# A change to a kernel

A Trainium2 kernel in Tile. Each change is traced through the code before it is run; then its result is given, and at the end why.

## The inputs

From the reference program:

~~~python
D_MODEL = 1024
BATCH = 1
SEQ = 512
DEPTH = 2
N_MIXERS = 2
N_MLA = (DEPTH + 1) // 2
N_HGRN = DEPTH // 2
MLA_HEADS = 8
MLA_Q_LORA = 512
MLA_KV_LORA = 256
MLA_NOPE = 128
MLA_ROPE = 64
MLA_V = 128
ROPE_BASE = 10000.0
ATTN_BLOCK = 128
HGRN_HEADS = 8
HGRN_DK = D_MODEL // HGRN_HEADS
HGRN_DV = D_MODEL // HGRN_HEADS
HGRN_CHUNK = 32
D_FF = 4 * D_MODEL
EPS = 1e-6
DEPTH_2 = 1
HEAD_DIM = 64
DSA_HEADS = 16
DSA_KV_DIM = 64
IDX_HEADS = 8
IDX_DIM = 32
DSA_TOPK = 256
NSA_HEADS = 16
NSA_KV_HEADS = 2
NSA_GROUP = NSA_HEADS // NSA_KV_HEADS
CMP_BLOCK = 32
CMP_STRIDE = 16
SEL_BLOCK = 64
SEL_TOPN = 4
WINDOW = 512
SSD_INNER = 2 * D_MODEL
SSD_HEAD_DIM = 64
SSD_HEADS = SSD_INNER // SSD_HEAD_DIM
SSD_GROUPS = 4
SSD_HPG = SSD_HEADS // SSD_GROUPS
SSD_STATE = 128
SSD_CONV_DIM = SSD_INNER + 2 * SSD_GROUPS * SSD_STATE
CONV_WIDTH = 4
SSD_CHUNK = 128
D_FF_2 = 4 * D_MODEL
Q_BLOCK = 128
NEG = -1e30
D_IN = sum(IN_SPLITS)
_drawn_inputs = setup_inputs
def setup_inputs(seed=0):
    out = dict(first_inputs(seed))
    for name, value in second_inputs(seed + 1).items():
        if name != "x":
            out[name + "_2"] = value
    return out
def setup_inputs(seed=0):
    import zlib
    import numpy as np
    out = dict(_drawn_inputs(seed))
    spreads = {}
    factors = {'hgrn_lb_logits': 8.0,
     'norm1_g_2': 6.174,
     'dsa_q_norm_2': 8.0,
     'dsa_k_norm_2': 8.0,
     'nsa_q_norm_2': 8.0,
     'nsa_k_norm_2': 8.0,
     'nsa_cmp_pos_2': 8.0,
     'ssd_conv_b_2': 8.0,
     'ssd_d_2': 8.0,
     'ssd_norm_g_2': 8.0,
     'norm2_g_2': 4.874}
    for name, (base, spread) in spreads.items():
        noise = np.random.default_rng([zlib.crc32(name.encode()), seed]).standard_normal(out[name].shape)
        drawn = base * np.exp(spread * noise) if base else spread * noise
        out[name] = jnp.asarray(drawn.astype(out[name].dtype))
    for name, factor in factors.items():
        out[name] = (out[name] * factor).astype(out[name].dtype)
    return out
~~~

## The kernel

This version passes the check below. Parts that the changes do not touch are left out, as marked.

~~~python
import math
from contextlib import ExitStack, nullcontext
import numpy as np
import concourse.bass as bass
import concourse.tile as tile
from concourse import mybir
from concourse._compat import with_exitstack
from concourse.masks import make_identity
F32 = mybir.dt.float32
F32R = mybir.dt.float32r
I32 = mybir.dt.int32
U32 = mybir.dt.uint32
# ... lines 13 to 16 left out
S, D, NT, KD = 512, 1024, 4, 8
DFF = 4096
EPS = 1e-6
# ... lines 20 to 25 left out
class Kern:
# ... lines 27 to 36 left out
        self.late = []
# ... lines 38 to 72 left out
    def sbank(self):
        return self.ss.tile([128, 512], F32, name="psc", tag="ss")
# ... lines 75 to 86 left out
    def mm3(self, p, ah, al, bh, bl, start, stop):
        mm = self.nc.tensor.matmul
        mm(p, ah, bh, start=start, stop=False)
        mm(p, ah, bl, start=False, stop=False)
        mm(p, al, bh, start=False, stop=stop)
    def split_ps(self, h, l, src):
        self.nc.scalar.copy(h, src)
        self.nc.vector.tensor_sub(l, src, h)
    def silu2(self, dst, src, t):
        self.nc.scalar.activation(t, src, AF.Tanh, scale=0.5)
        self.nc.vector.scalar_tensor_tensor(dst, t, 1.0, src, op0=ALU.add, op1=ALU.mult)
    def rsqrt(self, ss, n, k=1, eps=EPS):
        nc = self.nc
        P = ss.shape[0]
        x = self.small(k, "rx")[:P]
        y = self.small(k, "ry")[:P]
        t = self.small(k, "rt")[:P]
        nc.vector.tensor_scalar(x, ss, 1.0 / n, eps, op0=ALU.mult, op1=ALU.add)
        nc.vector.tensor_scalar(y.bitcast(I32), x.bitcast(I32), -0.5, float(0x5F3759DF), op0=ALU.mult, op1=ALU.add)
        nc.vector.tensor_scalar(x, x, -0.5, None, op0=ALU.mult)
        for _ in range(3):
            if k == 1:
                nc.vector.scalar_tensor_tensor(t, y, x, y, op0=ALU.mult, op1=ALU.mult)
            else:
                nc.vector.tensor_mul(t, y, y)
                nc.vector.tensor_mul(t, t, x)
            nc.vector.scalar_tensor_tensor(y, t, 1.5, y, op0=ALU.add, op1=ALU.mult)
        return y
# ... lines 115 to 153 left out
    def dense_a(self, W, cols, X, nk, evac, halves=False, fill=False):
        nc = self.nc
        Wv = W.rearrange("(k p) n -> p k n", p=128)
        wr, wc = (self.fwr, self.fwc) if fill else (self.wr, self.wc)
        per = max(1, (1024 if fill else 2048) // (nk * 128))
        i = 0
        wait = []
        while i < len(cols):
            g = 1
            while g < per and i + g < len(cols) and cols[i + g][0] == cols[i + g - 1][0] + 128:
                g += 1
            c0 = cols[i][0]
            last = cols[i + g - 1][1]
            with self.soon(fill):
                r = self.raw(Wv[:, :, c0:c0 + (g - 1) * 128 + last], wr)
            for j in range(g):
                m = cols[i + j][1]
                with self.soon(fill):
                    w = self.chunk(r[:, :, j * 128:j * 128 + m], wc, early=halves and i + j < EA)
                p = self.bank()
                def products(a, b, p=p, w=w, m=m):
                    for k in range(nk):
                        self.mm3(p[:m, a:b], w[:, 0, k], w[:, 1, k], X(k, 0)[:, a:b], X(k, 1)[:, a:b],
                                 k == 0, k == nk - 1)
                def rest(n, p=p, m=m, products=products):
                    products(256, 512)
                    evac(n, p[:m])
                if halves:
                    products(0, 256)
                    wait.append(lambda n=i + j, rest=rest: rest(n))
                    continue
                products(0, 512)
                with self.soon(fill):
                    evac(i + j, p[:m])
            i += g
        if halves:
            self.finish_late()
            for f in wait:
                f()
# ... lines 193 to 195 left out
        self.late = []
# ... lines 197 to 226 left out
        for tb in range(NT):
            evac(tb, ps[tb][:, :n])
    def section(self, W, k0, X, nk, evac, bridge=None, pools=(None, None)):
# ... lines 230 to 267 left out
        for _ in self.section(*args, **kw):
# ... lines 269 to 271 left out
        for tb in range(NT):
# ... lines 273 to 277 left out
        for tb in range(NT):
# ... lines 279 to 281 left out
        for tb in range(NT):
# ... lines 283 to 288 left out
        for tb in range(NT):
# ... lines 290 to 312 left out
        for tb in range(NT):
# ... lines 314 to 332 left out
    def bridge(self, st, acc, g_out, g_in, alloc=None, xn=None):
# ... lines 334 to 342 left out
        sums, xt, todo = {}, [], []
# ... lines 344 to 352 left out
        def half(tb, c):
# ... lines 354 to 365 left out
            def second():
                if acc is not None:
                    for c_ in range(2):
                        f = slice(c_ * 512, c_ * 512 + 512)
                        nc.vector.scalar_tensor_tensor(h[:, f], a[:, f], r1, h[:, f], op0=ALU.mult, op1=ALU.add)
                        if g_in is not None:
                            square(tb, c_, h)
                if g_in is not None:
                    r = total(tb)
                    for c_ in range(2):
                        f = slice(c_ * 512, c_ * 512 + 512)
                        nc.vector.scalar_tensor_tensor(x[:, f], h[:, f], r, g2[:, f], op0=ALU.mult, op1=ALU.mult)
# ... lines 378 to 388 left out
    def mlp(self, X, w1, w2, g_out, g_next, alloc=None):
# ... lines 390 to 415 left out
    def softmax(self, pool, score, mask, gate=None):
# ... lines 417 to 419 left out
        for b in range(4):
            W = 128 * (b + 1)
            p = pool.tile([128, W], F32, name=f"p{b}", tag=f"p{b}", bufs=self.pbufs)
            ps = self.sbank()
            score(b, ps[:, :W], W)
            nc.vector.tensor_tensor_reduce(out=p, in0=ps[:, :W], in1=mask(b, W), scale=1.0, scalar=BIG, op0=ALU.add,
# ... lines 426 to 428 left out
            if gate is not None:
                nc.vector.tensor_scalar(p, p, rc[:, b:b + 1], gate[:, b:b + 1], op0=ALU.mult, op1=ALU.mult)
# ... lines 431 to 434 left out
    def pv(self, pool, p, v, po, start, stop):
        nc = self.nc
        for kb in range(4):
            W = 512 - 128 * kb
# ... lines 439 to 443 left out
            self.split_ps(pT[:, 0, :W], pT[:, 1, :W], t[:, :W])
            self.mm3(po[:, kb * 128:], v(kb, 0), v(kb, 1), pT[:, 0, :W], pT[:, 1, :W],
                     start and kb == 0, stop and kb == 3)
    def pv2(self, pool, p, v, po, start, stop):
        nc = self.nc
        for kb in range(4):
            W = 512 - 128 * kb
# ... lines 451 to 455 left out
            self.split_ps(pT[:, 0, :W], pT[:, 1, :W], t[:, :W])
# ... lines 457 to 467 left out
    def rope_tables(self, pool, tmp, positions):
# ... lines 469 to 476 left out
        for tb in range(NT):
# ... lines 478 to 481 left out
        for tb in range(NT):
# ... lines 483 to 485 left out
        nc.vector.tensor_scalar(kk, ang, 1.0 / (2 * math.pi), magic, op0=ALU.mult, op1=ALU.add)
# ... lines 487 to 490 left out
        for c in (c1, c2, c3):
            nc.vector.scalar_tensor_tensor(ang, kk, -c, ang, op0=ALU.mult, op1=ALU.add)
# ... lines 493 to 497 left out
        nc.vector.tensor_scalar(ang, ang, -1.0, math.pi / 2, op0=ALU.mult, op1=ALU.add)
        nc.scalar.activation(tab[:, :, :32], ang, AF.Sin)
        return tab
    def rope(self, pool, src, n, tab, tb):
# ... lines 502 to 504 left out
        cos = tab[:, tb, None, :32].to_broadcast([128, n, 32])
        sin = tab[:, tb, None, 32:].to_broadcast([128, n, 32])
# ... lines 507 to 513 left out
    def mla(self, X, g_next):
# ... lines 515 to 518 left out
        with ExitStack() as st:
# ... lines 520 to 523 left out
            win = A["mla_w_in"][0].rearrange("(k p) n -> p k n", p=128)
# ... lines 525 to 529 left out
            def norm_lat(p, n, g, dst, tb):
                r = self.rsqrt(self.sumsq(p, n), n)
# ... lines 532 to 534 left out
            self.dense_b(lambda a, b: win[:, a:b, 0:512], X, KD, 512,
                         lambda tb, p: norm_lat(p, 512, gq, lambda a, b, hl: cq[hl], tb))
            gkv = self.gain(A["mla_kv_norm"][0], 256)
            def evac_kv(tb, p):
# ... lines 539 to 548 left out
                ts = slice(tb * 128, tb * 128 + 128)
                nc.scalar.copy(krr[:, ts], t[:, :128])
                nc.vector.tensor_copy(krl[:, ts], t[:64, 128:256])
            self.dense_b(lambda a, b: win[:, a:b, 512:832], X, KD, 320, evac_kv)
# ... lines 553 to 558 left out
            for sec in range(2):
# ... lines 560 to 564 left out
                for tb in range(NT):
                    t = slice(tb * 128, tb * 128 + 128)
                    for k in range(4):
                        self.mm3(ps[tb][:, :256], CQ(k, 0)[:, t], CQ(k, 1)[:, t], w[:, 0, k], w[:, 1, k], k == 0, k == 3)
# ... lines 569 to 574 left out
                for tb in range(NT):
                    t = slice(tb * 128, tb * 128 + 128)
                    p = self.bank()
                    for k in range(2):
                        self.mm3(p, CKV(k, 0)[:, t], CKV(k, 1)[:, t], w[:, 0, k], w[:, 1, k], k == 0, k == 1)
                    self.split_ps(v[0][:, tb], v[1][:, tb], p)
# ... lines 581 to 584 left out
                for i in range(4):
# ... lines 586 to 590 left out
                    for k in range(4):
                        self.mm3(p, wq[:, 0, k, i % 2], wq[:, 1, k, i % 2], CQ(k, 0), CQ(k, 1), k == 0, k == 3)
                    self.split_ps(qn[:, 0], qn[:, 1], p)
                    p = self.bank()
                    for k in range(2):
                        self.mm3(p, wk[:, 0, k, i], wk[:, 1, k, i], CKV(k, 0), CKV(k, 1), k == 0, k == 1)
# ... lines 597 to 604 left out
                    def score(b, ps, W):
                        q = slice(b * 128, b * 128 + 128)
                        self.mm3(ps, qn[:, 0, q], qn[:, 1, q], kn[:, 0, :W], kn[:, 1, :W], True, False)
# ... lines 608 to 612 left out
                    self.split_ps(oT[0][:, i], oT[1][:, i], po)
# ... lines 614 to 620 left out
    def hgrn(self, X, g_next):
# ... lines 622 to 624 left out
        with ExitStack() as st:
            w2 = lambda name, tag, bufs, dt=F32, n=S: pl.tile([128, n], dt, name=name, tag=tag, bufs=bufs)
            self.spill_h()
            pl = self.pool("hgp", 1, st)
            win = A["hgrn_w_in"][0]
            winv = win.rearrange("(k p) n -> p k n", p=128)
# ... lines 631 to 637 left out
            nc.scalar.activation(lg, lg, AF.Exp)
            nc.vector.tensor_add(ls, lg[:, 0], lg[:, 1])
            nc.vector.reciprocal(ls, ls)
            for i in range(2):
                nc.vector.tensor_mul(lg[:, i], lg[:, i], ls)
            nc.vector.tensor_add(lb, lg[:, 0], lg[:, 1])
            nc.vector.tensor_sub(lb, lb, lg[:, 0])
            nc.vector.tensor_scalar(oml, lb, -1.0, 1.0, op0=ALU.mult, op1=ALU.add)
# ... lines 646 to 652 stand in the diff
            bdm = pl.tile([128, 4, 4, C], F32, name="bdm")
            nc.gpsimd.memset(bdm, 1.0)
            nc.gpsimd.affine_select(bdm, bdm, pattern=[[0, 4], [C, 4], [1, C]], compare_op=ALU.is_ge, fill=0.0,
                                    base=0, channel_multiplier=-1)
            am = pl.tile([128, S], F32, name="am")
            nc.gpsimd.memset(am, 0.0)
            ones = pl.tile([128, 1], F32, name="ones")
            nc.gpsimd.memset(ones, 1.0)
# ... lines 661 to 663 left out
            self.dense_b(lambda a, b: winv[:, a:b, 2048:2560], X, KD, 512,
                         lambda tb, p: self.split_ps(vs[0][0][:, tb], vs[0][1][:, tb], p))
            def values():
                vs[1] = new_v()
                for c in range(2):
                    r = self.raw(winv[:, :, 2560 + c * 256:2816 + c * 256])
                    ws = [self.chunk(r[:, k:k + 4]) for k in (0, 4)]
                    for tb in range(NT):
                        t = slice(tb * 128, tb * 128 + 128)
                        f = slice(c * 256, c * 256 + 256)
                        p = self.bank()[:, :256]
                        for k in range(KD):
                            w = ws[k // 4]
                            self.mm3(p, X(k, 0)[:, t], X(k, 1)[:, t], w[:, 0, k % 4], w[:, 1, k % 4], k == 0, k == KD - 1)
                        self.split_ps(vs[1][0][:, tb, f], vs[1][1][:, tb, f], p)
                        yield
            self.lo = EN(nc, CL)
# ... lines 681 to 683 left out
            def early():
                upto = next(out)
# ... lines 686 to 690 left out
            inp = lambda h: self.hgrn_inputs(w2, win, X, h, lb, oml, rst, D)
            cur = inp(0)
            for _ in cur:
                pass
            for h in range(H):
# ... lines 696 to 700 left out
                for _ in self.hgrn_head(pl, w2, h % 4, vs[h // 4], oT[h // 4], *D.pop(h), on, bdm, am, ones):
                    next(nxt, None)
                    if h in (1, 2, 3):
                        next(extra, None)
# ... lines 705 to 713 left out
                pass
        return bridge[2]
    def hgrn_inputs(self, w2, win, X, h, lb, oml, rst, D):
        nc = self.nc
        C = 32
        ch = lambda t: t.rearrange("p (n c) -> p n c", c=C)
        tbc = lambda t: t.rearrange("p (b n c) -> p b n c", n=4, c=C)
        bcn = lambda t: t.to_broadcast([128, 16, C])
# ... lines 722 to 730 stand in the diff
                nc.vector.tensor_scalar(k, sg, oml[:, h:h + 1], lb[:, h:h + 1], op0=ALU.mult, op1=ALU.add)
                nc.scalar.activation(sg, k, AF.Ln)
                nc.vector.tensor_scalar(k, k, -1.0, 1.0, op0=ALU.mult, op1=ALU.add)
                nc.vector.tensor_tensor_scan(b, rst.rearrange("p n c -> p (n c)"), sg, 0.0, ALU.mult, ALU.add)
        def split(name, x):
            hi, lo = w2(name, "tr", TR, F32R), w2(name, "tr", TR, F32R)
            nc.scalar.copy(hi, x)
            EN(nc, SL).tensor_sub(lo, x, hi)
            return hi, lo
        self.dense_a(win, [(1024 + h * 128, 128)], X, KD, lambda _, p: evac(1, p))
        yield
        self.dense_a(win, [(h * 128, 128)], X, KD, lambda _, p: evac(0, p))
        self.dense_a(win, [(3072 + h * 128, 128)], X, KD, lambda _, p: evac(2, p))
        bref = ch(b)[:, :, C // 2:C // 2 + 1]
        blast = ch(b)[:, :, C - 1:C]
        dec = w2("dec", "dec", 2, n=32)
# ... lines 747 to 753 left out
        d = w2("d", "ta", TA)
        nc.vector.tensor_sub(ch(d), ch(b), bcn(bref))
        e = w2("e", "ta", TA)
# ... lines 757 to 759 left out
        e = w2("e", "ta", TA)
# ... lines 761 to 765 left out
        xf = w2("xf", "xf", 1, n=NT * 6 * C).rearrange("p (b n c) -> p b n c", n=6, c=C)
        kd = w2("kd", "ta", TA)
        d = w2("d", "ta", TA)
        nc.vector.tensor_sub(ch(d), bcn(blast), ch(b))
        nc.scalar.activation(d, d, AF.Exp)
        bc = lambda n, m: d3[:, :, n:n + 1].unsqueeze(3).to_broadcast([128, NT, m, C])
# ... lines 772 to 778 left out
        EN(nc, KL).tensor_sub(kx[:, 1], xf, kx[:, 0])
        e = w2("e", "ta", TA)
# ... lines 781 to 783 left out
        nc.vector.tensor_mul(tbc(e)[:, :, 1:], tbc(e)[:, :, 1:], pre.unsqueeze(3).to_broadcast([128, NT, 3, C]))
        qs = split("qs", e)
        D[h] = gs, kr, qr, kx, kd, qd, qs, d4
    def hgrn_head(self, pl, w2, i, v, oT, gs, kr, qr, kx, kd, qd, qs, d4, on, bdm, am, ones):
        nc = self.nc
        C = 32
        T = [slice(tb * 128, tb * 128 + 128) for tb in range(NT)]
        hs = slice(i * 128, i * 128 + 128)
        tr = lambda name: [w2(name, "tr", TR, F32R) for _ in range(2)]
        t = self.tbank()
        for tb in range(NT - 1):
            nc.tensor.transpose(t[:, T[tb]], kd[:, T[tb]], self.ident)
        kt = tr("kt")
        self.split_ps(kt[0][:, :384], kt[1][:, :384], t[:, :384])
        pa = self.sbank()
        for tb in range(NT):
            self.mm3(pa[:, T[tb]], kr[0][:, T[tb]], kr[1][:, T[tb]], qr[0][:, T[tb]], qr[1][:, T[tb]], True, True)
            for j in range(1, 4):
                x = slice(j * (j - 1) // 2, j * (j + 1) // 2)
                c = slice(tb * 128 + j * C, tb * 128 + j * C + C)
                kj = [kx[:, hl, tb, x].rearrange("p n c -> p (n c)") for hl in range(2)]
                self.mm3(pa[:j * C, c], kj[0], kj[1], qd[0][:, c], qd[1][:, c], True, True)
        nc.vector.copy_predicated(am, bdm.rearrange("p a b c -> p (a b c)").bitcast(U32), pa)
        ah = tr("am")
        self.split_ps(ah[0], ah[1], am)
        yield
        pu = self.sbank()
        for tb in range(NT - 1):
            self.mm3(pu[:, T[tb]], kt[0][:, T[tb]], kt[1][:, T[tb]], v[0][:, tb, hs], v[1][:, tb, hs], True, True)
        stt = w2("stt", "ta", TA)
        nc.scalar.copy(stt[:, T[0]], pu[:, T[0]])
        for tb in (1, 2):
            nc.vector.scalar_tensor_tensor(stt[:, T[tb]], stt[:, T[tb - 1]], d4[:, tb:tb + 1], pu[:, T[tb]],
                                           op0=ALU.mult, op1=ALU.add)
        sh = tr("sth")
        self.split_ps(sh[0][:, :384], sh[1][:, :384], stt[:, :384])
        yield
        po = self.obank()
        for tb in range(NT):
            s = T[tb]
            self.mm3(po[:, s], v[0][:, tb, hs], v[1][:, tb, hs], ah[0][:, s], ah[1][:, s], True, tb == 0)
            if tb:
                self.mm3(po[:, s], sh[0][:, T[tb - 1]], sh[1][:, T[tb - 1]], qs[0][:, s], qs[1][:, s], False, True)
        sq = w2("sq", "ta", TA)
        nc.scalar.activation(sq, po, AF.Square)
        yield
# ... lines 830 to 836 stand in the diff
        t = self.tbank()
        for tb in range(NT):
            nc.tensor.transpose(t[:, T[tb]], r[:, tb:tb + 1].to_broadcast([128, 128]), self.ident)
        nc.vector.tensor_mul(y, y, t)
        self.split_ps(oT[0][:, i], oT[1][:, i], y)
    def bc_row(self, pool, src, n, name):
        t = pool.tile([128, n], F32, name=name, bufs=1)
        self.nc.sync.dma_start(t, bc_rows(src, n))
        return t
    def normed_keys(self, pl, src, n, m, gain, dst, low):
# ... lines 847 to 853 left out
        nc.vector.tensor_reduce(ss, j, axis=AX.X, op=ALU.add)
        r = self.rsqrt(ss, 64, q)
        nc.vector.tensor_mul(j, src, r.unsqueeze(2).to_broadcast([P, q, 64]))
        for i in range(n):
            f = slice(i * m, i * m + m)
            nc.vector.tensor_mul(j[:, f], j[:, f], gain(i)[:P, None, :].to_broadcast([P, m, 64]))
        kp = pl.tile([128, q, 3, 64], F32R, name="kp3", tag="kp3", bufs=1)[:P]
        nc.scalar.copy(kp[:, :, 0:2], j.unsqueeze(2).to_broadcast([P, q, 2, 64]))
# ... lines 862 to 872 left out
    def query_sums(self, pl, p, raw, ss, tb):
# ... lines 874 to 877 left out
        nc.vector.tensor_reduce(ss[:, tb], j, axis=AX.X, op=ALU.add)
    def normed_queries(self, pl, raw, ss, qT):
        nc = self.nc
        r = self.rsqrt(ss.rearrange("p b h -> p (b h)"), 64, 32).rearrange("p (b h) -> p b h", h=8)
        for tb in range(NT):
            q = raw[:, tb].rearrange("p (h c) -> p h c", c=64)
            nc.vector.tensor_mul(q, q, r[:, tb].unsqueeze(2).to_broadcast([128, 8, 64]))
# ... lines 885 to 893 left out
    def queries(self, pl, c0, qT):
        raw = pl.tile([128, NT, 512], F32, name="qraw", tag="qraw", bufs=1)
        ss = pl.tile([128, NT, 8], F32, name="qss", tag="qss", bufs=1)
        self.dense_b(lambda a, b: self.win2[:, a:b, c0:c0 + 512], self.X2, KD, 512,
                     lambda tb, p: self.query_sums(pl, p, raw, ss, tb))
        self.normed_queries(pl, raw, ss, qT)
    def block2(self, X, right, xp):
        nc, A = self.nc, self.A
        self.banks(*BATT)
        self.win = win = A["w_in_2"][0]
        self.win2 = win.rearrange("(k p) n -> p k n", p=128)
        dt = lambda n, name: [self.dram.tile([128, S], F32, name=name, tag=name, bufs=n) for _ in range(n)]
        self.gd, self.zd, self.rd = dt(24, "gd"), dt(16, "zd"), [dt(8, "ra"), dt(8, "rb")]
        with ExitStack() as left:
# ... lines 908 to 913 left out
            self.fl = self.pool("fill", 2, left)
            self.fwr, self.fwc = self.pool("fwr", 2, left), self.pool("fwc", 2, left)
            with ExitStack() as att:
                self.wr, self.wc = self.pool("awr", 2, att), self.pool("awc", 2, att)
                self.dsa(X, win)
                self.nsa(X, win)
            self.banks(*BSSD)
            yT, rb = self.ssd(X, win, xp)
# ... lines 922 to 937 left out
    def fill_in(self, base, tiles, silu, dst):
        def evac(i, p):
            o = self.fl.tile([128, S], F32, name="fo", tag="fo")
            if silu:
                self.silu2(o, p, self.fl.tile([128, S], F32, name="fg", tag="fg"))
# ... lines 943 to 945 left out
        self.dense_a(self.win, [(base + t * 128, 128) for t in tiles], self.X2, KD, evac, fill=True)
    def fill_gates(self, br, m0=0, m1=8):
        self.fill_in(8440, [br * 8 + m for m in range(m0, m1)], False, self.gd)
    def fill_z(self, m0, m1):
        self.fill_in(3288, list(range(m0, m1)), True, self.zd)
    def fill_out(self, br, W, Y, m0=0, m1=8):
        nc = self.nc
        def evac(i, p):
# ... lines 954 to 957 left out
            nc.vector.scalar_tensor_tensor(o, g, 1.0, p, op0=ALU.add, op1=ALU.mult)
# ... lines 959 to 962 left out
        self.dense_a(W, [(m * 128, 128) for m in range(m0, m1)], Y, KD, evac, fill=True)
    def branch_out(self, W, k0, Y, evac):
        self.dense_a(W[k0 * 128:(k0 + 4) * 128], [(m * 128, 128) for m in range(8)], Y, 4, evac, fill=True)
    def dsa(self, X, win):
        nc, A = self.nc, self.A
        with ExitStack() as st:
# ... lines 969 to 976 left out
            with ExitStack() as st2:
# ... lines 978 to 982 left out
                def evac(tb, p):
                    nc.scalar.copy(kraw[:, 0, tb], p[:, 0:64])
                    self.split_ps(v[:, tb, :64], v[:, tb, 64:], p[:, 64:128])
# ... lines 986 to 1004 left out
                self.dense_b(lambda a, b: self.win2[:, a:b, 1024:1448], X, KD, 424, evac)
                self.normed_keys(ip, kraw, 1, NT, lambda i: gk, lambda i: kh[:, 0], lambda i: kl[:, 0])
                nc.vector.tensor_copy(dm[:, :128], self.causal(0, 128))
                for b in range(1, 4):
                    W = 128 * (b + 1)
                    ix = dm[:, OFF[b]:OFF[b] + W]
                    for h in range(8):
                        ps = self.sbank()
# ... lines 1013 to 1018 left out
                        else:
                            nc.vector.scalar_tensor_tensor(ix, rl[:, :W], iw[:, b, h:h + 1], ix, op0=ALU.mult, op1=ALU.add)
# ... lines 1021 to 1031 left out
            self.fill_gates(0)
            self.fill_gates(1)
            yT = [[self.b8([4, S], F32R, "yT") for _ in range(2)] for _ in range(2)]
            for pr in range(8):
                y = pl.tile([128, S], F32, name="y", tag="y", bufs=1)
                for e in range(2):
# ... lines 1038 to 1040 left out
                    def score(b, ps, W):
                        qq = slice(b * 128, b * 128 + 128)
# ... lines 1043 to 1049 left out
    def nsa(self, X, win):
        nc, A = self.nc, self.A
        with ExitStack() as st:
# ... lines 1053 to 1057 left out
            nc.vector.tensor_mul(gk, gk, gq[:, None, :].to_broadcast([128, 3, 64]))
# ... lines 1059 to 1079 left out
            for tb in range(NT):
                for hf in range(2):
                    c = 2 * tb + hf
                    r = slice(64 * hf, 64 * hf + 64)
# ... lines 1084 to 1091 left out
            nc.gpsimd.affine_select(ltm, ltm, pattern=[[1, 8], [-1, 8]], compare_op=ALU.is_gt, fill=0.0,
# ... lines 1093 to 1095 left out
            for g in range(2):
                fill = [lambda: (self.fill_out(0, A["w_br_dsa_2"][0], lambda k, hl: ya[k // 4][hl][:, k % 4])),
                        lambda: self.fill_z(0, 16)][g]
                yb.append(self.nsa_group(X, g, gk, pos, vis, anyv, keep, addc, ltm, fill))
            self.yT = yb
    def nsa_group(self, X, g, gk, pos, vis, anyv, keep, addc, ltm, fill):
        nc, A = self.nc, self.A
        with ExitStack() as st:
# ... lines 1104 to 1110 left out
            gv = pl.tile([128, NT, 8, 3], F32, name="gates")
            sm = pl.tile([128, 1280], F32, name="slm")
            pcT = [pl.tile([128, 2, S], F32R, name="pcT", bufs=2) for _ in range(2)]
            with ExitStack() as st2:
# ... lines 1115 to 1117 left out
                def evac(tb, p):
                    c2 = ip.tile([128, 2, 2, 64], F32, name="c2")
                    nc.scalar.copy(c2, p[:, 0:128].rearrange("p (a c) -> p a c", c=64).unsqueeze(2)
                                   .to_broadcast([128, 2, 2, 64]))
# ... lines 1122 to 1130 left out
                    self.split_ps(vv[:, tb, :, :64], vv[:, tb, :, 64:], kv[:, :, 1])
                    nc.scalar.activation(gv[:, tb], p[:, 384:408].rearrange("p (h r) -> p h r", r=3), AF.Tanh, scale=0.5)
                    nc.vector.tensor_scalar(gv[:, tb], gv[:, tb], 0.5, 0.5, op0=ALU.mult, op1=ALU.add)
# ... lines 1134 to 1136 left out
                self.dense_b(wsrc, X, KD, 408, evac)
                self.normed_keys(ip, kraw, 2, NT, lambda i: gk[:, 1 + i], lambda i: kS[i][:, 0], lambda i: kL[i][:, 0])
                for i in range(2):
# ... lines 1140 to 1142 left out
                    for k in range(16):
                        nc.vector.tensor_scalar(bl[:, k, 0:31], kcs[:, i, 2 * k + 1:2 * k + 482:16],
                                                pos[:, i, k:k + 1], None, op0=ALU.add)
# ... lines 1146 to 1148 left out
                    p = self.sbank()
                    for k in range(16):
                        self.mm3(p[:32, :64], bs[:, 0, k], bs[:, 1, k], w[:, 0, k], w[:, 1, k], k == 0, k == 15)
# ... lines 1152 to 1154 left out
                    else:
                        vc = ip.tile([32, 128], F32R, name="vc")
                        self.split_ps(vc[:, :64], vc[:, 64:], p[:32, :64])
# ... lines 1158 to 1160 left out
            with ExitStack() as st2:
# ... lines 1162 to 1165 left out
                b8n = lambda x: x.unsqueeze(2).to_broadcast([128, 8, 32])
                for tb in range(NT):
                    ps = self.sbank()
                    qq = slice(tb * 128, tb * 128 + 128)
# ... lines 1170 to 1175 left out
                    nc.vector.tensor_tensor(pcv, ps[:, :256].rearrange("p (h n) -> p h n", n=32),
                                            vis[:, tb, None, :].to_broadcast([128, 8, 32]), op=ALU.add)
# ... lines 1178 to 1182 left out
                    nc.vector.tensor_reduce(s8, pcv, axis=AX.X, op=ALU.add)
# ... lines 1184 to 1187 left out
                    nc.vector.tensor_reduce(pn, pcv.rearrange("p h n -> p n h"), axis=AX.X, op=ALU.add)
                    nc.vector.tensor_reduce(imp[:, tb], pn.rearrange("p (j n) -> p j n", n=4), axis=AX.X, op=ALU.add)
                    nc.vector.tensor_add(imp[:, tb, 1:], imp[:, tb, 1:], pn[:, 3:28:4])
                    nc.vector.tensor_mul(pcv, pcv, gv[:, tb, :, 0:1].to_broadcast([128, 8, 32]))
# ... lines 1192 to 1195 left out
                ii = imp.unsqueeze(2).to_broadcast([128, NT, 8, 8])
                jj = imp.unsqueeze(3).to_broadcast([128, NT, 8, 8])
                nc.vector.tensor_tensor(gt, ii, jj, op=ALU.is_gt)
                nc.vector.tensor_tensor(eq, ii, jj, op=ALU.is_equal)
                nc.vector.tensor_mul(eq, eq, ltm[:, None].to_broadcast([128, NT, 8, 8]))
                nc.vector.tensor_add(gt, gt, eq)
                nc.vector.tensor_reduce(imp, gt, axis=AX.X, op=ALU.add)
                nc.vector.tensor_scalar(imp, imp, 3.5, -NEG, op0=ALU.is_gt, op1=ALU.mult)
                for b in range(NT):
                    W = 128 * (b + 1)
                    nb = W // 64
                    nc.vector.tensor_tensor(sm[:, OFF[b]:OFF[b] + W].rearrange("p (j c) -> p j c", c=64),
                                            self.causal(b, W).rearrange("p (j c) -> p j c", c=64),
                                            imp[:, b, :nb].unsqueeze(2).to_broadcast([128, nb, 64]), op=ALU.add)
                for half in range(2):
# ... lines 1211 to 1214 left out
                    self.split_ps(pcT[half][:, 0], pcT[half][:, 1], t)
            fill()
            pl = self.pool("nsat", 2, st)
            yT = [self.b8([4, S], F32R, "yT") for _ in range(2)]
            for pr in range(4):
                y = pl.tile([128, S], F32, name="y", tag="y", bufs=1)
                for e in range(2):
# ... lines 1222 to 1224 left out
                    r = slice(32 * (i % 4), 32 * (i % 4) + 32)
                    for hl in range(2):
                        nc.tensor.matmul(po, vc4[r], pcT[i // 4][r, hl], start=hl == 0, stop=False)
                    for br in range(2):
                        def score(b, ps, W):
                            qq = slice(b * 128, b * 128 + 128)
# ... lines 1231 to 1233 left out
                        p = self.softmax(pl, score, mask, gate=gv[:, :, i, br + 1])
# ... lines 1235 to 1238 left out
    def ssd(self, X, win, xp):
        nc, A = self.nc, self.A
        with ExitStack() as st:
            pl = self.pool("ssdp", 1, st)
            ta = lambda name, tag="ta", bufs=NTA: pl.tile([128, S], F32, name=name, tag=tag, bufs=bufs)
# ... lines 1244 to 1260 left out
            tri = pl.tile([128, 128], F32, name="tri")
            nc.gpsimd.memset(tri, 1.0)
            nc.gpsimd.affine_select(tri, tri, pattern=[[1, 128]], compare_op=ALU.is_ge, fill=0.0, base=0,
# ... lines 1264 to 1267 left out
            def evac_dt(_, p):
                x = ta("dtx")
# ... lines 1270 to 1273 left out
                x = ta("dtx")[:, :128]
                m, e, s, r = (ta(n)[:, :128] for n in ("sm_", "se_", "ss_", "sr_"))
                nc.vector.tensor_tensor(x.rearrange("p (c h) -> p c h", h=32), t[:, :128].rearrange("p (c h) -> p c h", h=32),
                                        dtb[:, None, :].to_broadcast([128, NT, 32]), op=ALU.add)
# ... lines 1278 to 1280 left out
                nc.vector.tensor_scalar(s, e, 2.0, None, op0=ALU.add)
# ... lines 1282 to 1285 left out
                for n in (15, 13, 11, 9, 7, 5, 3):
                    nc.vector.scalar_tensor_tensor(r, r, 1.0 / n, e, op0=ALU.add, op1=ALU.mult)
                nc.vector.scalar_tensor_tensor(r, r, 1.0, s, op0=ALU.add, op1=ALU.mult)
                dtf = dt.rearrange("p c h -> p (c h)")
                nc.vector.scalar_tensor_tensor(dtf, r, 2.0, m, op0=ALU.mult, op1=ALU.add)
                da = ta("da")[:, :128]
                nc.vector.tensor_mul(da.rearrange("p (c h) -> p c h", h=32), dt, na[:, None, :].to_broadcast([128, NT, 32]))
                pc = self.sbank()
                nc.tensor.matmul(pc[:, :128], tri, da, start=True, stop=True)
# ... lines 1295 to 1300 left out
                nc.scalar.activation(fl(cd), pc[:, 128:256], AF.Exp)
            self.dense_a(win, [(8408, 32)], X, KD, evac_dt, fill=True)
            cwf = cw.rearrange("p a b -> p (a b)")
            nc.vector.tensor_scalar(cwf, cwf, 0.5, None, op0=ALU.mult)
            def conv(m, p, c):
                nc.scalar.activation(c, p, AF.Identity, bias=cw[:, 4, m:m + 1], scale=cw[:, 3, m:m + 1])
                for s in (1, 2, 3):
                    nc.vector.scalar_tensor_tensor(c[:, s:], p[:, :S - s], cw[:, 3 - s, m:m + 1], c[:, s:],
# ... lines 1309 to 1315 stand in the diff
            def prep(g):
                bmT, cmT, bmt = tr("bmT", "bm", 2), tr("cmT", "bc", 8), tr("bmt", "bc", 8)
                cbm = ta("cbm", "cbm", 2)
                def evac_b(_, p):
                    c = conv(16 + g, p, ta("cv", "cv", 2))
                    self.split_ps(bmT[0], bmT[1], c)
                    t = self.tbank()
# ... lines 1323 to 1338 stand in the diff
                for i in range(2):
                    xz[m + i] = b[:, 0, i], b[:, 1, i]
# ... lines 1341 to 1353 stand in the diff
            yd = [self.dram.tile([128, S], F32, name="yd", tag="yd", bufs=4) for _ in range(4)]
            def split_y(m, y):
                if m % 4 == 0:
                    yT[m // 4] = [(self.b8 if m < 8 else xt8)([4, S], F32R, "yT") for _ in range(2)]
                hi, lo = (x[:, m % 4] for x in yT[m // 4])
                nc.scalar.activation(hi, y, AF.Copy, scale=gn[:, m:m + 1])
                nc.vector.scalar_tensor_tensor(lo, y, gn[:, m:m + 1], hi, op0=ALU.mult, op1=ALU.subtract)
            def done(m, y):
                if m // 4 == 2:
                    nc.sync.dma_start(yd[m % 4], y)
                else:
                    split_y(m, y)
            def pair(m):
# ... lines 1367 to 1389 stand in the diff
                split_y(8 + i, y)
            pq = self.tbank()[:, :NT]
            for c in range(NT):
                nc.tensor.matmul(pq[:, c:c + 1], ssq[:, c * 128:c * 128 + 128], ones[:, :1], start=True, stop=True)
            r = self.rsqrt(pq, 2048, 4, 4 * EPS)
            t = self.tbank()
            for tb in range(NT):
                nc.tensor.transpose(t[:, tb * 128:tb * 128 + 128], r[:, tb:tb + 1].to_broadcast([128, 128]), self.ident)
# ... lines 1398 to 1400 left out
    def ssd_out(self, yT, rb, mxp):
        nc = self.nc
        mx = [[mxp.tile([128, 4, S], F32R, name="mxs", bufs=4) for _ in range(2)] for _ in range(2)]
        def evac(i, p):
# ... lines 1405 to 1408 left out
            nc.vector.scalar_tensor_tensor(g, g, 1.0, p, op0=ALU.add, op1=ALU.mult)
# ... lines 1410 to 1413 left out
        for i in range(8):
            p = self.bank()
            for a in (0, 8):
                r = self.raw(Wv[:, a:a + 8, i * 128:i * 128 + 128], self.fwr)
                w = self.chunk(r, self.fwc)
                for k in range(8):
                    y = yT[(a + k) // 4]
                    self.mm3(p, w[:, 0, k], w[:, 1, k], y[0][:, k % 4], y[1][:, k % 4], a + k == 0, a + k == 15)
            evac(i, p)
        return mx
    def ssd_pair(self, ta, tr, m, xs, zs, cmT, bmt, cbm, dsk, dt, acum, dtd, cd, ssq, done):
        nc = self.nc
        t3 = lambda name: tr(name, "t3", NT3, 384)
        C = [slice(c * 128, c * 128 + 128) for c in range(NT)]
        bh = lambda x, n: x[:, :n, 2 * m:2 * m + 2].unsqueeze(3).to_broadcast([128, n, 2, 64])
# ... lines 1429 to 1432 left out
        a = ta("xa")
        nc.vector.tensor_mul(v(a[:, :384]), v(t[:, :384]), bh(dtd, 3))
        dh, dl = t3("xdd")
        self.split_ps(dh, dl, a[:, :384])
        a = ta("xa")
        nc.vector.tensor_mul(v(a), v(t), bh(dt, 4))
        xh, xl = tr("xdt")
        self.split_ps(xh, xl, a)
        ea = ta("ea")
        Ls = []
        for e in range(2):
            h = 2 * m + e
            t = self.tbank()
            for c in range(NT):
                nc.tensor.transpose(t[:, C[c]], acum[:, c, h:h + 1].to_broadcast([128, 128]), self.ident)
            L = ta("L")
            for c in range(NT):
                nc.scalar.activation(L[:, C[c]], t[:, C[c]], AF.Relu, bias=acum[:, c, h:h + 1], scale=-1.0)
            r = slice(64 * e, 64 * e + 64)
            nc.scalar.activation(ea[r, 128:], t[r, 128:], AF.Exp)
            nc.scalar.activation(L, L, AF.Exp, scale=-1.0)
            nc.vector.tensor_mul(L, L, cbm)
            Lh, Ll = tr("Lh")
            self.split_ps(Lh, Ll, L)
            Ls.append((Lh, Ll))
        yield
        pu = self.sbank()
        for c in range(3):
            self.mm3(pu[:, C[c]], bmt[0][:, C[c]], bmt[1][:, C[c]], dh[:, C[c]], dl[:, C[c]], True, True)
        st = ta("st")
        nc.scalar.copy(st[:, C[0]], pu[:, C[0]])
        for c in (1, 2):
            for e in range(2):
                f = slice(c * 128 + e * 64, c * 128 + e * 64 + 64)
                b = slice(c * 128 - 128 + e * 64, c * 128 - 64 + e * 64)
                nc.vector.scalar_tensor_tensor(st[:, f], st[:, b], cd[:, c, 2 * m + e:2 * m + e + 1], pu[:, f],
                                               op0=ALU.mult, op1=ALU.add)
        sh, sl = t3("sth")
        self.split_ps(sh, sl, st[:, :384])
        yield
        y = ta("y")
        for e in range(2):
            Lh, Ll = Ls[e]
            r = slice(64 * e, 64 * e + 64)
            py = self.sbank()
            for c in range(NT):
                f = slice(c * 128 + e * 64, c * 128 + e * 64 + 64)
                self.mm3(py[:64, C[c]], xh[:, f], xl[:, f], Lh[:, C[c]], Ll[:, C[c]], True, True)
            nc.vector.scalar_tensor_tensor(y[r], xs[r], dsk[r, m:m + 1], py[:64], op0=ALU.mult, op1=ALU.add)
        po = self.sbank()
        for c in (1, 2, 3):
            self.mm3(po[:, C[c]], sh[:, C[c - 1]], sl[:, C[c - 1]], cmT[0][:, C[c]], cmT[1][:, C[c]], True, True)
# ... lines 1485 to 1492 left out
        done(m, y)
NB8 = 12
SOON = 1000
NWC = 4
LAG = 1
EA = 0
EB = 0
QK, TA, TR = 5, 5, 12
# ... lines 1501 to 1515 stand in the diff
TBUFS = 3
def build(tc, A, out, stages=ALL_STAGES):
    with ExitStack() as ctx:
        k = Kern(tc, ctx, A, out)
        x = A["x"].rearrange("b s d -> (b s) d")
        o = out.rearrange("b s d -> (b s) d")
        k.load_h(x)
        ng = A["norm_gains"]
# ... lines 1524 to 1532 left out
        X = k.norm_in(gains[stages[0]], alloc(stages[0]))
        for i, st in enumerate(stages):
            nxt = stages[i + 1] if i + 1 < len(stages) else None
            g = gains[nxt] if nxt else None
            if st == "mla":
                X = k.mla(X, g)
            elif st.startswith("mlp"):
                j = int(st[3:])
                X = k.mlp(X, A["mlp_w1"][j], A["mlp_w2"][j], ng[j, 3], g, alloc(nxt))
            elif st == "hgrn":
                X = k.hgrn(X, g)
            elif st == "b2":
# ... lines 1545 to 1552 left out
def kernel(**inputs):
# ... lines 1554 to 1557 left out
    for name in _INS:
        a = np.ascontiguousarray(inputs[name])
# ... lines 1560 to 1568 left out
~~~

## The check

Each version is built for the chip and then run in the instruction-level simulator with its race detector on. The run must end, and the outputs must be finite and agree with the reference within bounds. A version can fail by a data race, a semaphore race, a deadlock, NaN or inf, wrong values, a read of memory that it has not written, or a refusal by the build. The simulator fills memory that was never written with NaN and refuses most reads of bytes that still belong to an earlier tile. Tile gives a tile its slot at its first write; tiles of one tag take their slots in the order in which the code first writes them, while other ready work may be reordered; a deadlock over slots is found when the kernel is built.

## Change 1, to the kernel above

~~~diff
--- before.py
+++ after.py
@@ -646,7 +646,7 @@
             on = pl.tile([128, 1], F32, name="on")
             nc.sync.dma_start(on, bass.AP(tensor=A["hgrn_o_norm"].tensor, offset=A["hgrn_o_norm"].offset,
                                           ap=[[1, 128], [1, 1]]))
-            nc.vector.tensor_scalar(on, on, 0.5, None, op0=ALU.mult)
+            if HT: nc.vector.tensor_scalar(on, on, 0.5, None, op0=ALU.mult)
             rst = pl.tile([128, 16, C], F32, name="rst")
             nc.gpsimd.memset(rst, 1.0)
             nc.gpsimd.memset(rst[:, :, 0:1], 0.0)
@@ -722,9 +722,9 @@
         q, k, b, gs = (w2(n, "qkbg", QK) for n in ("q", "k", "b", "gs"))
         def evac(which, p):
             if which == 0:
-                self.silu2(q, p, w2("t", "ta", TA))
+                self.silu2(q, p, w2("t", "ta", TA)) if HT else nc.scalar.activation(q, p, AF.Silu)
             elif which == 2:
-                self.silu2(gs, p, w2("t", "ta", TA))
+                self.silu2(gs, p, w2("t", "ta", TA)) if HT else nc.scalar.activation(gs, p, AF.Silu)
             else:
                 sg = w2("sg", "ta", TA)
                 nc.scalar.activation(sg, p, AF.Sigmoid)
@@ -830,7 +830,7 @@
         pq = self.sbank()
         for tb in range(NT):
             nc.tensor.matmul(pq[:, tb:tb + 1], sq[:, T[tb]], ones, start=True, stop=True)
-        r = self.rsqrt(pq[:, :4], 128, 4, 4 * EPS)
+        r = self.rsqrt(pq[:, :4], 128, 4, 4 * EPS if HT else EPS)
         y = w2("y", "ta", TA)
         nc.vector.scalar_tensor_tensor(y, po, on, gs, op0=ALU.mult, op1=ALU.mult)
         yield
@@ -1309,7 +1309,7 @@
                                                    op0=ALU.mult, op1=ALU.add)
                 t = ta("ct")
                 nc.scalar.activation(t, c, AF.Tanh)
-                nc.vector.scalar_tensor_tensor(c, t, 1.0, c, op0=ALU.add, op1=ALU.mult)
+                EN(nc, CE).scalar_tensor_tensor(c, t, 1.0, c, op0=ALU.add, op1=ALU.mult)
                 return c
             ssq = pl.tile([128, S], F32, name="ssq")
             bc = {}
@@ -1323,16 +1323,18 @@
                     for tb in range(NT):
                         nc.tensor.transpose(t[:, tb * 128:tb * 128 + 128], c[:, tb * 128:tb * 128 + 128], self.ident)
                     self.split_ps(bmt[0], bmt[1], t)
-                self.dense_a(win, [(5336 + (16 + g) * 128, 128)], X, KD, evac_b, fill=True)
-                self.dense_a(win, [(5336 + (20 + g) * 128, 128)], X, KD,
-                             lambda _, p: self.split_ps(cmT[0], cmT[1], conv(20 + g, p, ta("cv", "cv", 2))), fill=True)
-                pb = self.sbank()
-                for tb in range(NT):
-                    s = slice(tb * 128, tb * 128 + 128)
-                    self.mm3(pb[:, s], bmT[0][:, s], bmT[1][:, s], cmT[0][:, s], cmT[1][:, s], True, True)
-                nc.vector.tensor_mul(cbm.rearrange("p (c i) -> p c i", i=128), pb.rearrange("p (c i) -> p c i", i=128),
-                                     tri[:, None, :].to_broadcast([128, NT, 128]))
+                def second():
+                    self.dense_a(win, [(5336 + (20 + g) * 128, 128)], X, KD,
+                                 lambda _, p: self.split_ps(cmT[0], cmT[1], conv(20 + g, p, ta("cv", "cv", 2))), fill=True)
+                def masked():
+                    pb = self.sbank()
+                    for tb in range(NT):
+                        s = slice(tb * 128, tb * 128 + 128)
+                        self.mm3(pb[:, s], bmT[0][:, s], bmT[1][:, s], cmT[0][:, s], cmT[1][:, s], True, True)
+                    nc.vector.tensor_mul(cbm.rearrange("p (c i) -> p c i", i=128), pb.rearrange("p (c i) -> p c i", i=128),
+                                         tri[:, None, :].to_broadcast([128, NT, 128]))
                 bc[g] = (cmT, bmt, cbm)
+                return [lambda: self.dense_a(win, [(5336 + (16 + g) * 128, 128)], X, KD, evac_b, fill=True), second, masked]
             xz = {}
             def inputs(m):
                 b = self.b8([2, 2, S], F32, "xz")
@@ -1341,13 +1343,11 @@
                     nc.sync.dma_start(xz[m + i][1], self.zd[m + i])
                 return [lambda i=i: self.dense_a(win, [(5336 + (m + i) * 128, 128)], X, KD,
                                                  lambda _, p: conv(m + i, p, xz[m + i][0]), fill=True) for i in range(2)]
-            def drain(n):
-                for f in todo[:n]:
-                    f()
-                del todo[:n]
-            prep(0)
-            todo = inputs(0)
-            drain(2)
+            conv_in = {}
+            for f in prep(0):
+                f()
+            for f in inputs(0):
+                f()
             yb = self.yT
             self.fill_out(1, A["w_br_nsa_2"][0], lambda k, hl: yb[k // 4][hl][:, k % 4])
             yT = {}
@@ -1367,23 +1367,31 @@
                 return self.ssd_pair(ta, tr, m, *xz[m], *bc[m // 4], dsk, dt, acum, dtd, cd, ssq, done)
             cur = pair(0)
             next(cur)
-            next(cur)
+            gates = list(range(8))
+            preps = {}
             for m in range(16):
-                if m < 15:
+                g, r = m // 4 + 1, m % 4
+                if m % 2 == 0 and m + 2 < 16:
+                    conv_in[m], conv_in[m + 1] = inputs(m + 2)
+                if r == 1 and g < 4:
+                    preps[m], preps[m + 1], late = prep(g)
+                gate = lambda: self.fill_gates(2, gates[0], gates.pop(0) + 1)
+                if r == 3 and g < 4:
+                    late()
+                if m + 1 < 16:
                     after = pair(m + 1)
                     next(after)
-                if m % 2 == 0 and m + 2 < 16:
-                    todo += inputs(m + 2)
-                    if (m + 2) % 4 == 0:
-                        prep((m + 2) // 4)
-                if m in G2:
-                    todo += [lambda i=i: self.fill_gates(2, i, i + 1) for i in G2[m]]
-                drain(1 if m < 12 else 8)
-                if m < 15:
-                    next(after)
+                if m in conv_in:
+                    conv_in[m]()
+                elif gates:
+                    gate()
+                next(cur)
+                if m in preps:
+                    preps[m]()
+                elif m in GD and gates:
+                    gate()
                 next(cur, None)
                 cur = after
-                drain(4)
             for i in range(4):
                 y = ta("y")
                 nc.sync.dma_start(y, yd[i])
@@ -1501,15 +1509,17 @@
 SL, KL, CL = 0, 0, 0
 EN = lambda nc, i: (nc.vector, nc.gpsimd)[i]
 BP = 1
+HT = 0
+CE = 0
 LP = 1
-G2 = {1: (0, 1), 4: (2, 3), 7: (4, 5), 10: (6, 7)}
+GD = 0, 3, 4, 7, 8, 11, 12, 13
 NT3 = 6
 PBUFS = 2
 NPB = 2
 DPB = 2
 DTB = 2
 NTB = 2
-BSSD = 2, 3, 0, 3
+BSSD = 2, 4, 0, 2
 BATT = 2, 3, 1, 2
 NTA = 10
 NTR = 12
~~~

### Trace

1. Inventory, in diff order.
 - (a) HGRN `on`: the 0.5 scaling now runs only `if HT`.
 - (b) HGRN `evac`: with HT false, q and gs come from one `AF.Silu` activation of PSUM `p`. The `ta` scratch tile is not allocated.
 - (c) HGRN eps: `4 * EPS if HT else EPS`.
 - (d) `conv`: the last op goes through `EN(nc, CE)`.
 - (e) `prep(g)`: returns three closures. Tags bm (2), bc (8), cbm (2), and cv (2).
 - (f) `drain`/`todo` are replaced by `conv_in`. The group 0 closures run at once.
 - (g) The pair loop is reordered, with new `gates`, `preps`, `late`.
 - (h) Constants: HT=0, CE=0, GD replaces G2, and BSSD goes from 2,3,0,3 to 2,4,0,2.

2. (a) to (c). Does dropping the factors keep the value? `silu2` computes `(tanh(x/2)+1)*x`, which is 2·silu(x).
 - Before, q was doubled, so `po` was doubled and mean(po²) was four times larger. `4 * EPS` made `po*r` equal to o/sqrt(ms+EPS). Now `po` is o and eps is EPS, giving the same quotient.
 - Before, gs was 2·silu and `on` was halved. Now gs is silu and `on` is whole.
 - All three switches test the same HT, so values agree. `on` is still written by its `dma_start` before `scalar_tensor_tensor(y, po, on, gs...)` reads it.
 - The left-out middle of `hgrn_inputs` could treat q specially, but the old `4 * EPS` only fits a plain factor of two.

3. Is the Silu operand legal? ScalarE reads PSUM and writes SBUF. The Trainium skill's ScalarE page lists `Silu` among the activation functions. The destination q or gs is a `[128, 512]` F32 tile, as before. Bias and scale are defaults. Removing `w2("t","ta",TA)` takes one first write out of tag ta, which adds no wait. Whether the simulator models Silu is not visible in the code, so a small risk stays.

4. (d) `EN(nc, 0)` is `nc.vector`, the old engine, with the same operands. Closed by `(nc.vector, nc.gpsimd)[i]`.

5. (h) Banks. 2+4+0+2 = 8, as 2+3+0+3 was.
 - `BATT = 2, 3, 1, 2` has a 1 in the third place and attention uses `po`, while SSD calls no `obank`. The reading bank, ss, o, t fits, though `banks` itself is left out.
 - Can two tbanks block `ssd_pair`? Phase 1 takes one `t` for the x transposes, read by the two `tensor_mul` lines, then one per e. Each e's `t` is read by Relu and Exp activations. At no place are three needed together: the first `t` is last read by `v(t)` before e=0.
 - `evac_b` takes one and releases it with `split_ps(bmt...)`. At the end `pq` is read by `rsqrt`, then a second `t` is taken.
 - sbank, with four: pu, py, py, po and the `pb` of `masked` are each read right after their matmuls. No cycle.

6. (e) Closures of `prep`. For g=1 at m=1: r=1, g=1<4, so `preps[1], preps[2], late = prep(1)`, and `bc[1]` is set.
 - m=1: `preps[1]()` writes bmT(1) and bmt(1). m=2: `preps[2]()` writes cmT(1). m=3: `late()` writes cbm(1), then `pair(4)` evaluates `*bc[1]`. Every part is written before its read.
 - Repeats at m=5,6,7 and 9,10,11. At m=13, g is 4, so there is no call. At m=15 `late()` is skipped by `g < 4`.
 - The outer `g, r` assignments do not reach the closures, because `prep` has its own parameter g.

7. Slots of those tags, assuming `tr` returns hi and lo as its unpacking shows.
 - bc: 4 per group. Before m=5 groups 0 and 1 hold 8. `preps[5]` wants 2, and group 0's last reader is pair 3's phase 3, in iteration 3. Freed.
 - bm: bmT(2) is first written at m=5, and bmT(1) was last read by `late()` at m=3. Freed.
 - cbm: at m=7 cbm(2) needs cbm(0), last read in pair 3's phase 1. Freed.
 - cv is used and split at once.

8. (g) Inputs.
 - m=0: `conv_in[0], conv_in[1] = inputs(2)`, `pair(1)` reads xz[1] convolved before the loop, then `conv_in[0]()` makes conv 2.
 - m=1: `pair(2)` reads xz[2], ready; `conv_in[1]()` makes conv 3.
 - m=12: `inputs(14)`, then conv 14. m=13: `pair(14)`, then conv 15. m=14: `pair(15)`, ready.
 - Each lambda binds `i=i`, and m is the parameter of `inputs`.
 - The xz tile for m+2 needs a slot while xz(m) lives; xz(m-2) ended with pair m-1 in iteration m-1. With at most four yT halves that makes six live b8 tiles, as many as pool `b2` has.

9. Generator steps. `ssd_pair` has two yields. Pair 0 gets one `next` before the loop. In each iteration the following pair gets phase 1, then `next(cur)` runs phase 2 and `next(cur, None)` runs phase 3 with `done`. At m=15 no `after` is built, and pair 15 gets phases 2 and 3. All 16 finish.

10. Rings in the new order.
 - t3 (6): xdd(m) 2, xdd(m+1) 2, then sth(m) 2: six, and xdd(m) is freed by the `pu` matmuls. xdd(m+2) follows sth(m)'s last read in phase 3.
 - tr (12): xdt 2 plus Lh 4 per pair, two pairs, 12 exactly. Pair m+2's phase 1 comes after pair m's phase 3. This assumes the hidden default uses NTR.
 - ta (10): one `ea` per live pair plus short-lived tiles. The old code held a `y` or `st` similarly. Fits.

11. Gates. conv_in has keys 0..13 and preps has 1,2,5,6,9,10. GD's eight entries miss preps, so each pops one: `gates[0]` is evaluated before `gates.pop(0)`, giving (0,1), ... (7,8). All eight are filled by m=13, and at m=14 `elif gates` is false.

12. Does `split_y(12)` collide with X? The old code emptied `todo` with `drain(... else 8)` at m=12, ahead of `done(12)`. Now conv 15 and gate 7 read X in iteration 13, while `yT[3]` takes `xt8` tiles in iteration 12.
 - The definition of `xt8` is left out. `yd` staging suggests that it draws on X's slots.
 - If so, the write of `hi` waits until X is released, which needs the iteration 13 matmuls. Those need fwr, fwc, a bank and `ta("ct")`. None reads yT[3].
 - Waiting costs one ta slot for y(12), beside ea(13) and ea(14): about 3 of 10, leaving room for xa, L, ct.
 - Other ready work can pass the blocked write, so no cycle forms. Ordering of reads before the new write comes from the slot release, so there is no stale read either.

13. Weighing. The scaling algebra closes, all producers precede consumers, and slot counts fit. The riskiest new access is the first write of `yT[3]` at m=12 with X still to be read, closed by the independence of `conv_in[13]()` and the last gate from yT[3]. Smaller doubts are the Silu model and the hidden `banks`. A pass is forecast.

Verdict before the run: it passes the check (chance of passing: 82 in 100).

### Result

The version passed the check.

## Why change 1 passed

A near version read memory that it had not written, or went out of bounds:

~~~text
RuntimeError: Attempt to read data for sbuf tensor cbm_19327 (id: 2358) accessed memory that's potentially conflicting with
  - slm_15928 (line 1112, 
~~~

From that version to this one:

~~~diff
--- before.py
+++ after.py
@@ -1377,4 +1377,6 @@
                     preps[m], preps[m + 1], late = prep(g)
                 gate = lambda: self.fill_gates(2, gates[0], gates.pop(0) + 1)
+                if r == 3 and g < 4:
+                    late()
                 if m + 1 < 16:
                     after = pair(m + 1)
@@ -1385,6 +1387,4 @@
                     gate()
                 next(cur)
-                if r == 3 and g < 4:
-                    late()
                 if m in preps:
                     preps[m]()
@@ -1513,5 +1513,5 @@
 CE = 0
 LP = 1
-GD = (0, 3, 4, 7, 8, 11)
+GD = 0, 3, 4, 7, 8, 11, 12, 13
 NT3 = 6
 PBUFS = 2
~~~

The easiest place to break was the moment `cbm` for the next group is written. `prep(1)` at m=1 only stores tiles in `bc[1]`. Its third closure, `masked`, returned as `late`, is the sole writer of that `cbm`, through `nc.vector.tensor_mul(cbm...)`. `pair(4)` takes the tile through `*bc[m // 4]`, and its first phase, run by `next(after)` at m=3, reads it in `nc.vector.tensor_mul(L, L, cbm)`.

Here `if r == 3 and g < 4: late()` stands ahead of `after = pair(m + 1)`, so the write is traced first and the dependency follows. m=7 and m=11 repeat this for groups 2 and 3.

The near version called `late()` after `next(cur)`, so the first phase read `cbm` with no earlier write. The message names a read of a `cbm` tile that meets bytes of `slm`, an `nsa_group` tile. That is likely `cbm` of group 1, whose slot still held the older tile's bytes; the message prints no group.

The deciding rule comes from the check's statement and the message: a tile gets its slot at its first write, and most reads of bytes that still belong to an earlier tile are refused, as this one of `cbm` was. The gate list also differs, but touches no `cbm`.

On a chip. No chip run of this version is shown, and a pass in the simulator leaves that open.

The trace in hindsight. The forecast was right. Step 6 decided it: `late()` at m=3 comes before `pair(4)`, with the same order at m=7 and m=11. Recounted, the gates (eight, done by m=13), the t3 six and the tr twelve hold.

Step 3 is false where it says "takes one first write out of tag ta": the code had two per head, for q and for gs.

The pass settles for this run that Silu is modelled, that the bank tuple 2, 4, 0, 2 works, and that the late `yT[3]` writes cause no build deadlock. Step 5 rested on the left-out `banks`, step 10 on the hidden `tr` default, and step 12 on the left-out `xt8` and on a guess that other ready work passes the blocked write.

To carry over. When a preparation routine is split into deferred closures and its tiles are published at once, find the first generator step that reads each tile and check that the closure writing it is called before that step.
